# A change to a kernel

A Trainium2 kernel in raw Bass for eight cores. Each change is traced through the code before it is run; then its result is given, and at the end why.

## The inputs

From the reference program:

~~~python
D_MODEL = 1024
BATCH = 16
SEQ = 2048
DEPTH = 2
N_MIXERS = 2
GRID_W = 64
RMS_EPS = 1e-6
GN_EPS = 1e-6
ROPE_THETA = 10000.0
RET_HEADS = 4
RET_QK_DIM = D_MODEL // RET_HEADS
RET_V_DIM = 2 * RET_QK_DIM
RET_CHUNK = 128
RET_QK_W = RET_HEADS * RET_QK_DIM
RET_V_W = RET_HEADS * RET_V_DIM
RET_IN_W = 2 * RET_QK_W + 2 * RET_V_W
ATTN_HEAD_DIM = 128
ATTN_Q_HEADS = D_MODEL // ATTN_HEAD_DIM
ATTN_KV_HEADS = 2
ATTN_GROUP = ATTN_Q_HEADS // ATTN_KV_HEADS
ATTN_IN_W = (ATTN_Q_HEADS + 2 * ATTN_KV_HEADS) * ATTN_HEAD_DIM
Q_BLOCK = 128
D_FF = 4 * D_MODEL
N_RET_LAYERS = (DEPTH + 1) // 2
N_ATTN_LAYERS = DEPTH // 2
kernel_name = "hybrid_retention_gqa_axial_encoder"
def setup_inputs(seed: int = 0) -> dict:
    key = jax.random.key(seed)
    ks = jax.random.split(key, 16)
    f32 = jnp.float32
    def w(k, shape, fan_in):
        return jax.random.normal(k, shape, f32) * (fan_in ** -0.5)
    def gain(k, shape):
        return 1.0 + 0.05 * jax.random.normal(k, shape, f32)
    base = jnp.log(-jnp.log(1.0 - 2.0 ** (-5.0 - jnp.arange(RET_HEADS, dtype=f32))))
    return {
        "x": jax.random.normal(ks[0], (BATCH, SEQ, D_MODEL), f32),
        "norm_mix": gain(ks[1], (DEPTH, D_MODEL)),
        "norm_mlp": gain(ks[2], (DEPTH, D_MODEL)),
        "mlp_w1": w(ks[3], (DEPTH, D_MODEL, D_FF), D_MODEL),
        "mlp_w2": w(ks[4], (DEPTH, D_FF, D_MODEL), D_FF),
        "ret_w_in": w(ks[5], (N_RET_LAYERS, D_MODEL, RET_IN_W), D_MODEL),
        "ret_w_out": w(ks[6], (N_RET_LAYERS, RET_V_W, D_MODEL), RET_V_W),
        "ret_decay_fwd": base[None, :] + 0.05 * jax.random.normal(ks[7], (N_RET_LAYERS, RET_HEADS), f32),
        "ret_decay_bwd": base[None, :] + 0.05 * jax.random.normal(ks[8], (N_RET_LAYERS, RET_HEADS), f32),
        "attn_w_in": w(ks[9], (N_ATTN_LAYERS, D_MODEL, ATTN_IN_W), D_MODEL),
        "attn_w_out": w(ks[10], (N_ATTN_LAYERS, D_MODEL, D_MODEL), D_MODEL),
        "attn_q_norm": gain(ks[11], (N_ATTN_LAYERS, ATTN_HEAD_DIM)),
        "attn_k_norm": gain(ks[12], (N_ATTN_LAYERS, ATTN_HEAD_DIM)),
        "final_norm": gain(ks[13], (D_MODEL,)),
    }
~~~

## The kernel

This version passes the check below. Parts that the changes do not touch are left out, as marked.

~~~python
import contextlib
import numpy as np
import concourse.bass as bass
import concourse.mybir as mybir
from concourse.bass_utils import run_bass_kernel_spmd
F32 = mybir.dt.float32
BF16 = mybir.dt.bfloat16
AF = mybir.ActivationFunctionType
ALU = mybir.AluOpType
AX = mybir.AxisListType
NCORES = 8
D = 1024
SEQ = 2048
NSEQ = 2
KB = 1024
NCT = 2 * 256 + 256 + 256 + 4 + 128
NRING = 6
R0 = 64 * KB
# ... lines 19 to 47 left out
def build():
# ... lines 49 to 59 left out
    gains_d = din("gains", [5, 128, D])
    qkg_d = din("qkg", [128, 256])
    dec_d = din("dec", [128, 8])
    cosr_d = din("cos_r", [128, SEQ])
    sinr_d = din("sin_r", [128, SEQ])
    cosa_d = din("cos_a", [SEQ, 64])
    sina_d = din("sin_a", [SEQ, 64])
    y_d = nc.dram_tensor("y", [NSEQ, SEQ, D], F32, kind="ExternalOutput").ap()
    yg_d = nc.dram_tensor("yg_scr", [SEQ, 2048], BF16, kind="Internal").ap()
    xn_d = nc.dram_tensor("xn_scr", [SEQ, D], BF16, kind="Internal").ap()
    at_d = nc.dram_tensor("at_scr", [SEQ, 512], F32, kind="Internal").ap()
    with contextlib.ExitStack() as es:
        def zone(name, nbytes):
            return es.enter_context(nc.sbuf_tensor("sb_" + name, [128, nbytes // 4], F32))
        Mz = zone("M", R0 + 47360)
        uTz = zone("uT", 32 * KB)
        ringz = zone("ring", NRING * 8 * KB)
        Uz = zone("U", 4 * KB)
        Gz = zone("G", 8 * KB)
        Cz = zone("C", 4 * (NCT - 128))
        stz = zone("st", 1280)
        ps = es.enter_context(nc.psum_tensor("psall", [128, 8, 512], F32))
        def view(z, off, dims, dt):
            n = int(np.prod(dims)) * (4 if dt == F32 else 2)
            ap = z[:, off // 4:(off + n) // 4]
            if dt == BF16:
                ap = ap.bitcast(BF16)
            if len(dims) == 2:
                ap = ap.rearrange("p (a b) -> p a b", a=dims[0])
            elif len(dims) == 3:
                ap = ap.rearrange("p (a b c) -> p a b c", a=dims[0], b=dims[1])
            elif len(dims) == 4:
                ap = ap.rearrange("p (a b c d) -> p a b c d", a=dims[0], b=dims[1], c=dims[2])
            return ap
        def M(off, dims, dt):
            return view(Mz, off, dims, dt)
        X = M(0, [16, D], F32)
        uT = view(uTz, 0, [8, SEQ], BF16)
        U = view(Uz, 0, [2, D], BF16)
        G = view(Gz, 0, [2, D], F32)
        CT = view(Cz, 0, [NCT - 128], F32)
        T_ij, T_up, T_dn = CT[:, 0:512], CT[:, 512:768], CT[:, 768:1024]
        ident = view(stz, 0, [128], BF16)
        lg = view(stz, 256, [8], F32)
        gc = view(stz, 288, [8], F32)
        epsv = view(stz, 320, [1], F32)
        onev = view(stz, 324, [1], F32)
        zcol = view(stz, 328, [2, 4], F32)
        ssn = view(stz, 360, [16], F32)
        rsn = view(stz, 424, [16], F32)
        gst = view(stz, 488, [2, 2, 6], F32)
        gmv = view(stz, 584, [2, 2, 2], F32)
        grs = view(stz, 616, [2, 2], F32)
        gnm = view(stz, 632, [2, 2], F32)
        kss = view(stz, 888, [2, 2, 2], F32)
        qss = view(stz, 664, [2, 8], F32)
        rden = view(stz, 728, [2, 2, 2], F32)
        ssx = view(stz, 760, [16], F32)
        rsx = view(stz, 824, [16], F32)
        tid = M(R0 + 40 * KB, [128], F32)
        XS0 = M(16 * KB, [8, D], F32)
        U0 = M(48 * KB, [6, D], BF16)
        CS = M(0, [2, SEQ], F32)
        SB = M(16 * KB, [7, 2, 512], BF16)
        KZF = M(30 * KB, [14, 256], BF16)
        KZB = M(37 * KB, [2, 2, 256], BF16)
        SF = M(39 * KB, [2, 2, 512], BF16)
        ADT = M(43 * KB, [2, 512], BF16)
        QX = M(45 * KB, [2, 2, 2, 256], BF16)
        YGN = M(49 * KB, [4, 512], BF16)
        DTB = [M(53 * KB, [512], F32), M(57 * KB, [512], F32)]
        XIB = [M(55 * KB, [2, 256], F32), M(59 * KB, [2, 256], F32)]
        qT = M(R0, [2, SEQ], BF16)
        kT = M(R0 + 8 * KB, [2, SEQ], BF16)
        vR = M(R0 + 16 * KB, [16, 512], BF16)
        TF = [M(R0 + (32 + 2 * i) * KB, [512], F32) for i in range(7)]
        SG = [TF[0], TF[1], TF[2], TF[6]]
        YL = [M(i * 4 * KB, [16, 128], BF16) for i in (2, 3, 4, 5)] + [
            M(R0 + i * 4 * KB, [16, 128], BF16) for i in range(4)]
        h1 = M(R0, [8, SEQ], BF16)
# ... lines 140 to 146 stand in the diff
        Aq = M(R0 + 8 * KB, [2, 8, 128], F32)
        Bq = M(R0 + 16 * KB, [8, 128], F32)
        QR = M(R0 + 20 * KB, [2, 8, 128], BF16)
        PT = M(R0 + 24 * KB, [3, 1024], BF16)
        ON = M(R0 + 30 * KB, [2, 4, 128], BF16)
        va = M(R0 + 32 * KB, [16, 2, 130], BF16)
        Ak = [M(R0 + 41216, [2, 2, 128], F32), M(R0 + 24 * KB, [2, 2, 128], F32)]
        Bk = [M(R0 + 43264, [2, 2, 128], F32), M(R0 + 26 * KB, [2, 2, 128], F32)]
        KR = M(R0 + 45312, [2, 2, 2, 128], BF16)
        SQ = view(Gz, 0, [D], BF16)
        TK = view(Cz, 0, [2, 2, 128], F32)
        TQ = view(Cz, 2048, [2, 2, 128], F32)
        def ring_cols(slot):
            return view(ringz, slot * 8 * KB, [8, 512], BF16)
        def ring_rows(slot):
            return view(ringz, slot * 8 * KB, [4, D], BF16)
        def P(b):
            return ps[:, b, :]
        def P2(b):
            return ps[:, b:b + 2, :].rearrange("p a b -> p (a b)")
        def Pb(b):
            return ps[:, b, :].bitcast(BF16)
        def sem(name):
            return es.enter_context(nc.semaphore(name))
        p_tr, p_v, p_qk, p_kt, p_sb, p_sf, p_sc, p_y, p_g, p_o, p_h, p_w2, p_kv, p_q, p_s, p_av, p_op = [
            sem("p_" + n) for n in "tr v qk kt sb sf sc y g o h w2 kv q s av op".split()]
        a_rs, a_v, a_kz, a_yn, a_sg, a_gr, a_relu, a_exp, a_kv, a_qsq, a_krs, a_qrs, a_hc, a_lg, a_x, a_lo = [
            sem("a_" + n) for n in "rs v kz yn sg gr relu exp kv qsq krs qrs hc lg x lo".split()]
        d_c, d_ut, d_u, d_rope, d_sb, d_sf, d_adt, d_bn, d_nm, d_gt, d_add, d_h, d_kab, d_kss, d_qab, d_qss, d_ev, d_oadd, d_osq, \
            d_fin, d_x, d_hc, d_hz, d_va, d_lo = [sem("d_" + n) for n in (
# ... lines 177 to 184 stand in the diff
        m_g = [sem("m_g%d" % i) for i in range(2)]
        m_xs = [sem("m_xs%d" % i) for i in range(8)]
        m_xl = [sem("m_xl%d" % i) for i in range(8)]
# ... lines 188 to 193 stand in the diff
        m_qr = [sem("m_qr%d" % i) for i in range(2)]
        m_tq = [sem("m_tq%d" % i) for i in range(2)]
        m_on = [sem("m_on%d" % i) for i in range(2)]
        loads = weight_loads()
        slot_of, full_a, full_b = {}, {}, {}
        na, nb = [0] * NRING, [0] * NRING
        for i, ld in enumerate(loads):
            r = i % NRING
            na[r] += 16
            if ld[0] == "qk":
                nb[r] += 16
            slot_of[ld], full_a[ld], full_b[ld] = r, na[r], nb[r]
        def has_weights(e, ld):
            e.wait_ge(m_ring[slot_of[ld]], full_a[ld])
            if ld[0] == "qk":
                e.wait_ge(m_ringb[slot_of[ld]], full_b[ld])
        def last_use(ld):
            kind, s, k, i = ld
            return {"v": (p_v, 16 * (4 * s + k + 1)), "qk": (p_qk, 8 * (4 * s + k + 1)), "g": (p_g, 16 * (4 * s + k + 1)),
                    "ro": (p_o, 16 * (s + 1)), "w1": (p_h, 32 * (8 * s + k + 1)), "w2": (p_w2, 16 * (8 * s + k + 1)),
                    "kv": (p_kv, 8 * (s + 1)), "aq": (p_q, 32 * (s + 1)), "ao": (p_op, 32 * (s + 1))}[kind]
        def n_add(s, k, c):
            return 144 * s + 16 * k + c
        def n_u(s, k, c):
            return 48 * s + 16 * k + c
        def bank_v(c):
            return (4, 5, 6, 0)[c % 4]
        def bank_y(n):
            return (2, 3, 7)[n % 3]
        def u_ready(e, s, k, c):
            e.wait_ge(m_tu[c % 2], 16 * (n_u(s, k, c) // 2 + 1))
        def n_qx(hh, b):
            return 14 * hh + min(2 * b + 1, 14)
        def out_done(e, s, c):
            e.wait_ge(m_out[c % 8], 16 * (2 * s + c // 8 + 1))
        units = spare_units()
        unit_step = done_steps()
        units_at = {}
        for i, n in enumerate(unit_step):
            units_at.setdefault(n, []).append(i)
        unit_no = {u: i for i, u in enumerate(units)}
        tile_step = {(u[0], u[1]): unit_step[i] for i, u in enumerate(units) if u[2] == 1}
        def bank_of_unit(n):
            return (4 if n < 2 * Q_FIRST else 6) + n % 2
        def tensor_program(e):
            def mm(out, w, x, start, stop, shared=False):
                if shared:
                    return e.matmul(out, w, x, start=start, stop=stop, skip_group_check=True)
                return e.matmul(out, w, x, start=start, stop=stop)
            def first_transposes(c):
                b = (1, 2, 3, 7)[c % 4]
                e.wait_ge(d_u, c + 1)
                if c >= 4:
                    e.wait_ge(d_ut, c - 3)
                for k in range(8):
                    ins = e.transpose(Pb(b)[:, k * 128:(k + 1) * 128], U0[:, c % 6, k * 128:(k + 1) * 128], ident)
                ins.then_inc(p_tr, 1)
            def v_tile(s, h, c, w):
                hh = 4 * s + h
                if h == 0:
                    if s == 0:
                        e.wait_ge(d_ut, c + 1)
                    else:
                        e.wait_ge(m_xt[c % 4], 16 * (c // 4 + 1))
                if c >= 4:
                    e.wait_ge(a_v, 16 * hh + c - 3)
                elif h > 0 and c < 2:
                    e.wait_ge(d_sf, 14 * hh)
                elif h > 0 and c == 2:
                    e.wait_ge(d_adt, 8 * hh)
                elif h > 0:
                    e.wait_ge(d_gt, 16 * hh)
                elif s > 0:
                    e.wait_ge(d_add, 144)
                for k in range(8):
                    ins = mm(P(bank_v(c)), uT[:, k, c * 128:(c + 1) * 128], w[:, k, :], k == 0, k == 7)
                ins.then_inc(p_v, 1)
            def qk_unit(hh, tb, which, w):
                u = 8 * hh + 2 * (3 - tb) + (1 - which)
                b = 2 * (u % 2)
                if u % 8 >= 2:
                    e.wait_ge(d_rope, 2 * (u - 1))
                elif u % 8 == 0:
# ... lines 277 to 279 left out
                elif hh > 0:
# ... lines 281 to 289 left out
            def k_transposes(hh, b):
# ... lines 291 to 296 left out
                elif b == 6:
                    e.wait_ge(a_v, 16 * hh + 15)
                elif hh > 0:
# ... lines 300 to 419 left out
            def retention_out(s):
# ... lines 421 to 423 left out
                for c in range(16):
# ... lines 425 to 427 left out
                    elif c == 1:
# ... lines 429 to 438 left out
            def mlp_w1(s, l, q, t, w):
                base = 32 * (8 * s + 4 * l + q)
                order = t
                if q == 0:
                    for c in range(4 * t, 4 * t + 4):
                        u_ready(e, s, 2 * l, c)
# ... lines 445 to 493 left out
            def kv_pair(s, c):
# ... lines 495 to 499 left out
                u_ready(e, s, 1, c)
                u_ready(e, s, 1, c + 1)
# ... lines 502 to 612 left out
        def scalar_program(e):
# ... lines 614 to 622 left out
            def hc_make(h, hh):
                dtb, xib, z = DTB[h % 2], XIB[h % 2], zcol[:, h % 2, :]
                e.wait_ge(d_hc, 2 * hh + 1)
                if hh == 0 or hh == 4:
                    e.wait_ge(m_ct, 16 if hh == 0 else 32)
# ... lines 628 to 652 left out
            def retention_head(s, h):
# ... lines 654 to 693 left out
                def sg_first(n, b, i):
                    if 2 * b + i < 4:
                        e.wait_ge(g_rope, 16 * (hh + 1))
                    else:
                        e.wait_ge(g_yg, n - 3)
# ... lines 699 to 712 left out
                def normalised(b, i):
# ... lines 714 to 718 left out
                    else:
                        e.wait_ge(g_yg, n - 2)
# ... lines 721 to 753 left out
            def mlp(s, l):
                for q in range(4):
                    for t in range(4):
                        if q == 0 and t == 0:
                            if l == 0:
                                e.wait_ge(p_o, 16 * (s + 1))
                                e.wait_ge(g_yg, 64 * (s + 1))
# ... lines 761 to 782 left out
            def kv_pair(s, c):
# ... lines 784 to 791 left out
                if c == 0:
                    e.wait_ge(d_va, 1 + s)
                    e.wait_ge(g_h, 64 * (2 * s + 1))
                    if s == 0:
                        e.wait_ge(d_x, 16)
                        e.wait_ge(m_ux, 256)
# ... lines 798 to 845 left out
            e.wait_ge(m_dec, 16)
# ... lines 847 to 857 left out
        def vector_program(e):
# ... lines 859 to 870 left out
            def hc_make(h, hh):
                dtb, z = DTB[h % 2], zcol[:, h % 2, :]
                if hh == 0 or hh == 4:
                    e.wait_ge(m_ct, 16 if hh == 0 else 32)
# ... lines 875 to 877 left out
                e.wait_ge(g_yg, 16 * hh)
# ... lines 879 to 888 left out
            def rope_unit(hh, tb, which):
# ... lines 890 to 893 left out
                if u == 0 or u == 32:
                    e.wait_ge(m_cos, 16 * (u // 32 + 1))
                    e.wait_ge(m_sin, 16 * (u // 32 + 1))
                if u % 8 == 0:
                    e.wait_ge(d_hc, 2 * hh + 2)
                    e.wait_ge(g_yg, 16 * hh)
# ... lines 900 to 942 left out
            def retention_head(s, h):
                hh = 4 * s + h
                if hh == 0:
# ... lines 946 to 952 left out
                    e.wait_ge(m_dec, 16)
# ... lines 954 to 1002 left out
            def next_x_scale(c):
                e.wait_ge(a_x, c + 1)
                if c > 0:
                    e.wait_ge(m_ux, 16 * c)
# ... lines 1007 to 1061 left out
            def kv_products(s, c):
# ... lines 1063 to 1066 left out
                e.wait_ge(m_tk, 16 * (n + 1))
# ... lines 1068 to 1132 left out
            e.wait_ge(m_id, 16)
# ... lines 1134 to 1148 left out
        def gpsimd_program(e):
            issued = [0]
            def load_weights(n=1):
                for _ in range(n):
                    i = issued[0]
                    if i >= len(loads):
                        return
                    issued[0] += 1
                    ld = loads[i]
                    kind, s, k, j = ld
                    if i >= NRING:
                        done, of = last_use(loads[i - NRING])
                        e.wait_ge(done, of)
                    r = i % NRING
                    l, q = k // 4, k % 4
                    def cols(w, at):
                        return w[:, at:at + 512].rearrange("(k p) n -> p k n", p=128)
                    def rows(w, at):
                        return w[at:at + 512, :].rearrange("(k p) n -> p k n", p=128)
                    if kind == "qk":
                        buf = ring_cols(r)
                        src = wr_in.rearrange("(k p) n -> p k n", p=128)
                        e.dma_start(out=buf[:, :, 256:512], in_=src[:, :, 1024 + k * 256:1280 + k * 256]).then_inc(m_ringb[r], 16)
                        e.dma_start(out=buf[:, :, 0:256], in_=src[:, :, k * 256:(k + 1) * 256]).then_inc(m_ring[r], 16)
                    elif kind in ("v", "g"):
                        at = (2048 if kind == "v" else 4096) + k * 512
                        e.dma_start(out=ring_cols(r), in_=cols(wr_in, at)).then_inc(m_ring[r], 16)
                    elif kind == "ro":
                        e.dma_start(out=ring_rows(r), in_=rows(wr_out, j * 512)).then_inc(m_ring[r], 16)
                    elif kind == "w1":
                        e.dma_start(out=ring_cols(r), in_=cols(w1_d[l], q * 1024 + j * 512)).then_inc(m_ring[r], 16)
                    elif kind == "w2":
                        e.dma_start(out=ring_rows(r), in_=rows(w2_d[l], q * 1024 + j * 512)).then_inc(m_ring[r], 16)
                    elif kind == "kv":
                        e.dma_start(out=ring_cols(r), in_=cols(wa_in, 1024)).then_inc(m_ring[r], 16)
                    elif kind == "aq":
                        e.dma_start(out=ring_cols(r), in_=cols(wa_in, j * 512)).then_inc(m_ring[r], 16)
                    else:
                        e.dma_start(out=ring_rows(r), in_=rows(wa_out, j * 512)).then_inc(m_ring[r], 16)
            def rope_unit(hh, tb, which):
                u = 8 * hh + 2 * (3 - tb) + (1 - which)
                dst = kT if which else qT
                for half in range(2):
                    n = 2 * u + half
                    f0, f1 = TF[2 * (n % 3)], TF[2 * (n % 3) + 1]
                    e.wait_ge(d_rope, n + 1)
                    e.tensor_tensor(dst[:, half, tb * 512:(tb + 1) * 512], f0, f1,
                                    op=ALU.subtract if half == 0 else ALU.add).then_inc(g_rope, 1)
            def q_decayed(h, hh, b):
                xib = XIB[h % 2]
                if b == 0:
                    e.wait_ge(g_rope, 16 * (hh + 1))
                    e.wait_ge(a_hc, hh + 1)
                if b >= 2:
                    e.wait_ge(p_y, 16 * hh + 2 * (b - 2) + 2)
                for d in (1, 0):
                    if (d == 0 and b > 0) or (d == 1 and b < 7):
                        e.tensor_tensor(QX[:, b % 2, d, :, :], qT[:, :, b * 256:(b + 1) * 256],
                                        xib[:, d, :].unsqueeze(1).to_broadcast([128, 2, 256]), op=ALU.mult).then_inc(g_qx, 1)
            def gated_y(hh, b, i):
                n = 16 * hh + 2 * b + i
                e.wait_ge(a_yn, n + 1)
                e.wait_ge(d_gt, n + 1)
                if n >= 4:
                    e.wait_ge(m_yg[n % 4], 16 * (n // 4))
                e.tensor_tensor(YGN[:, n % 4, :], TF[3 + n % 3], SG[n % 4], op=ALU.mult).then_inc(g_yg, 1)
            def retention_head(s, h):
                hh = 4 * s + h
                if hh > 0:
                    load_weights()
                for tb in (3, 2, 1, 0):
                    rope_unit(hh, tb, 1)
                    rope_unit(hh, tb, 0)
                if hh == 0:
                    load_weights()
                if hh == 4:
                    for o in (11, 12, 13):
                        out_done(e, 0, o)
                q_decayed(h, hh, 0)
                load_weights()
                for b in range(8):
                    if b > 0:
                        gated_y(hh, b - 1, 0)
                        gated_y(hh, b - 1, 1)
                    if b < 7:
                        q_decayed(h, hh, b + 1)
                gated_y(hh, 7, 0)
                gated_y(hh, 7, 1)
                load_weights()
            def relu_square(s, l, q, t, m):
                n = 32 * (8 * s + 4 * l + q) + 8 * t + m
                if l == 1 and q == 0 and (t, m) == (2, 7):
                    e.wait_ge(m_on[0], 256 * (s + 1))
                    e.wait_ge(m_on[1], 256 * (s + 1))
                e.wait_ge(a_relu, n + 1)
                e.tensor_tensor(h1[:, m, t * 512:(t + 1) * 512], RL[1], RL[1], op=ALU.mult).then_inc(g_h, 1)
            def attention_tables():
                e.wait_ge(m_qkg, 16)
                for i in range(8):
# ... lines 1248 to 1261 stand in the diff
            def mlp(s, l):
                for q in range(4):
                    for t in range(4):
                        for m in range(1, 8, 2):
                            relu_square(s, l, q, t, m)
                    if l == 1 and q == 0:
                        load_weights(2)
                    if l == 0 and q == 3:
                        for c in range(0, 12, 2):
                            kv_rotate(s, c)
                            kv_scale(s, c)
                            if c == 4:
                                load_weights(2)
                    else:
                        load_weights(4)
            def kv_rotate(s, c):
                n = 8 * s + c // 2
                e.wait_ge(d_kab, n + 1)
                a, b = Ak[c // 14], Bk[c // 14]
                e.tensor_tensor(a[:, :, :, 0:64], a[:, :, :, 0:64], b[:, :, :, 64:128], op=ALU.subtract).then_inc(g_k, 1)
                e.tensor_tensor(a[:, :, :, 64:128], a[:, :, :, 64:128], b[:, :, :, 0:64], op=ALU.add).then_inc(g_k, 1)
            def kv_scale(s, c):
                n = 8 * s + c // 2
                e.wait_ge(a_krs, n + 1)
                e.wait_ge(g_k, 2 * n + 2)
                e.tensor_tensor(KR[:, (c // 2) % 2, :, :, :], Ak[c // 14],
                                kss[:, n % 2, :, :].unsqueeze(3).to_broadcast([128, 2, 2, 128]),
                                op=ALU.mult).then_inc(g_kr, 1)
            def q_rotate(s, c):
                n = 16 * s + c
                a = Aq[:, c % 2, :, :]
                e.wait_ge(d_qab, 2 * n + 2)
                e.tensor_tensor(a[:, :, 0:64], a[:, :, 0:64], Bq[:, :, 64:128], op=ALU.subtract)
                e.tensor_tensor(a[:, :, 64:128], a[:, :, 64:128], Bq[:, :, 0:64], op=ALU.add).then_inc(g_q, 1)
            def q_scale(s, c):
                n = 16 * s + c
                e.wait_ge(a_qrs, n + 1)
                e.wait_ge(g_q, n + 1)
                e.tensor_tensor(QR[:, c % 2, :, :], Aq[:, c % 2, :, :],
                                qss[:, c % 2, :].unsqueeze(2).to_broadcast([128, 8, 128]), op=ALU.mult).then_inc(g_qr, 1)
            def attention(s):
                for c in range(Q_FIRST):
                    q_rotate(s, c)
                    q_scale(s, c)
                    if c < 2:
                        kv_rotate(s, 12 + 2 * c)
                        kv_scale(s, 12 + 2 * c)
                load_weights(3)
                for c in range(Q_FIRST, 16):
                    q_rotate(s, c)
                    q_scale(s, c)
                load_weights(2)
            load_weights()
            e.wait_ge(m_xs[4], 16)
            load_weights()
            e.wait_ge(m_xs[2], 32)
            load_weights()
            e.wait_ge(m_xs[7], 32)
            load_weights(3)
# ... lines 1321 to 1328 stand in the diff
                mlp(s, 1)
        def sync_program(e):
            def gain(s, i):
                e.dma_start(out=G[:, GS[s][i], :], in_=gains_d[i]).then_inc(m_g[GS[s][i]], 16)
            def rotary_tables(s):
                if s > 0:
                    for o in range(4):
                        out_done(e, 0, o)
                e.dma_start(out=CS[:, 0, :], in_=cosr_d).then_inc(m_cos, 16)
                e.dma_start(out=CS[:, 1, :], in_=sinr_d).then_inc(m_sin, 16)
            def constants():
                e.dma_start(out=CT, in_=ctab_d[:, 0:NCT - 128]).then_inc(m_ct, 16)
            def store_y(hh, h, c):
                n = 16 * hh + c
                e.wait_ge(g_yg, n + 1)
                e.dma_start(out=yg_d[c * 128:(c + 1) * 128, h * 512:(h + 1) * 512], in_=YGN[:, n % 4, :]).then_inc(m_yg[n % 4], 16)
            def load_y(s, c):
                yl = c if c < 4 else 4 + c % 4
                if c == 0:
                    e.wait_ge(d_rope, 64 * (s + 1))
                if c == 2:
                    e.wait_ge(p_y, 64 * s + 56)
                if c == 4:
                    e.wait_ge(p_y, 64 * (s + 1))
                if c >= 8:
                    e.wait_ge(p_o, 16 * s + c - 3)
                e.wait_ge(m_yg[c % 4], 16 * (4 * (4 * s + 3) + c // 4 + 1))
                e.dma_start_transpose(out=YL[yl], in_=yg_d[c * 128:(c + 1) * 128, :]).then_inc(m_yl[yl], 16)
            def load_x(s, c):
                if 2 <= c < 6:
                    e.wait_ge(p_o, 16 * s + c - 1)
                if c == 6:
                    e.wait_ge(p_y, 64 * (s + 1))
                if c == 12:
                    for i in range(4):
                        e.wait_ge(m_yg[i], 16 * (16 * s + 16))
                if c >= 8:
                    e.wait_ge(m_xl[c % 8], 16 * (2 * s + 1))
                e.dma_start(out=X[:, c, :], in_=x_d[s, c * 128:(c + 1) * 128, :]).then_inc(m_xl[c % 8], 16)
            def transpose_u(s, k, c):
                n = n_u(s, k, c)
                e.wait_ge(d_u, 16 + n + 1)
                e.dma_start_transpose(out=uT[:, :, c * 128:(c + 1) * 128], in_=U[:, c % 2, :]).then_inc(m_tu[c % 2], 16)
            def retention(s):
                for h in range(4):
                    hh = 4 * s + h
                    for c in range(16):
                        store_y(hh, h, c)
                        if h == 3 and c == 3:
                            load_y(s, 0)
                            load_x(s, 0)
                        if h == 3 and c == 5:
                            load_y(s, 1)
                            load_x(s, 1)
                        if h == 3 and c in (9, 11):
                            load_y(s, 2 if c == 9 else 3)
# ... lines 1385 to 1410 stand in the diff
                if half == 0:
                    e.dma_start(out=QKG.rearrange("p a b -> p (a b)"), in_=qkg_d).then_inc(m_qkg, 16)
                else:
                    e.wait_ge(g_at, 4)
                e.dma_start(out=CSA[:, 0, :, :], in_=cosa_d[rows, :].rearrange("(c p) f -> p c f", p=128)).then_inc(m_csa, 16)
                e.dma_start(out=CSA[:, 1, :, :], in_=sina_d[rows, :].rearrange("(c p) f -> p c f", p=128)).then_inc(m_csb, 16)
# ... lines 1417 to 1426 stand in the diff
            def next_x_out(c):
                e.wait_ge(d_x, c + 1)
                e.dma_start(out=xn_d[c * 128:(c + 1) * 128, :], in_=UX).then_inc(m_ux, 16)
            def next_u(c):
                if c == 0:
                    e.wait_ge(p_h, 256)
                    e.wait_ge(m_ux, 16 * 16)
                if c >= 4:
                    e.wait_ge(m_xt[c % 4], 16 * (c // 4))
                e.dma_start_transpose(out=uT[:, :, c * 128:(c + 1) * 128], in_=xn_d[c * 128:(c + 1) * 128, :]
# ... lines 1437 to 1442 stand in the diff
                        next_x_out(c)
                        if c + 2 < 16:
                            next_x(c + 2)
                elif l == 0:
                    gain(s, 2)
                else:
                    for c in range(12, 16):
                        transpose_u(s, 2, c)
                    gain(s, 4)
                    if s == 0:
                        constants()
                        gain(1, 1)
                if l == 1 and s == 0:
                    for c in range(8):
                        next_u(c)
                if l == 0:
                    table_k(s, 0)
                    table_q(s, 0)
                    table_q(s, 1)
                for c in range(16):
                    if l == 0:
                        transpose_u(s, 1, c)
                        if c >= 4 and c % 2 == 0:
                            table_k(s, c - 2)
                            transpose_k(s, c - 4)
                    else:
                        if s == 0 and c < 8:
                            next_u(c + 8)
                        e.wait_ge(d_fin, 16 * s + c + 1)
                        if c >= 8:
                            out_done(e, s, c - 8)
                        e.dma_start(out=y_d[s, c * 128:(c + 1) * 128, :], in_=X[:, c, :]).then_inc(m_out[c % 8], 16)
            def table_k(s, c):
                n = 8 * s + c // 2
                if c > 0:
                    e.wait_ge(d_kab, n)
                elif s > 0:
                    e.wait_ge(d_hc, 16)
                    e.wait_ge(a_hc, 8)
# ... lines 1482 to 1488 stand in the diff
                if c >= 2:
                    e.wait_ge(d_qab, 32 * s + 2 * c - 2)
                e.dma_start(out=TQ[:, c % 2, :, :], in_=at_d[c * 128:(c + 1) * 128, 0:256].rearrange("p (a f) -> p a f", a=2)
                            ).then_inc(m_tq[c % 2], 16)
            def transpose_k(s, c):
                n = 8 * s + c // 2
                e.wait_ge(g_kr, n + 1)
                for j in range(2):
                    e.dma_start_transpose(out=kTa[:, :, (c + j) * 128:(c + j + 1) * 128],
                                          in_=KR[:, (c // 2) % 2, j, :, :].rearrange("p h d -> p (h d)")
                                          ).then_inc(m_kr[2 * ((c // 2) % 2) + j], 16)
            def transpose_q(s, c):
                e.wait_ge(g_qr, 16 * s + c + 1)
                e.wait_ge(p_kv, 8 * s + c // 2 + 1)
                e.dma_start_transpose(out=uT[:, :, c * 128:(c + 1) * 128],
                                      in_=QR[:, c % 2, :, :].rearrange("p h d -> p (h d)")).then_inc(m_qr[c % 2], 16)
            def transpose_o(s, hq):
                qb, h = hq // 8, hq % 8
                e.wait_ge(d_ev, 2 * (32 * s + hq) + 2)
                e.dma_start_transpose(out=uT[:, h, qb * 512:(qb + 1) * 512].rearrange("p (a q) -> p a q", a=4),
                                      in_=ON[:, hq % 2, :, :].rearrange("p a d -> p (a d)")).then_inc(m_on[hq % 2], 16)
            def attention(s):
                gain(s, 3)
                for c in range(Q_FIRST):
                    table_q(s, c + 2)
                    transpose_q(s, c)
                    if c == 0:
                        table_k(s, 14)
                    if c < 2:
                        transpose_k(s, 12 + 2 * c)
                for n in range(STEPS + 1):
                    if n % 8 == 0 and n > 0:
                        transpose_o(s, n // 8 - 1)
                    for c in range(Q_FIRST, 16):
                        if tile_step["q", c] + 10 == n:
                            transpose_q(s, c)
                            if c + 2 < 16:
                                table_q(s, c + 2)
                    for c in range(12):
                        if tile_step["o", c] + 10 == n:
                            transpose_u(s, 2, c)
                for c in range(12):
                    if tile_step["o", c] + 10 > STEPS:
                        transpose_u(s, 2, c)
            e.dma_start(out=tid, in_=ctab_d[:, NCT - 128:NCT]).then_inc(m_id, 16)
            e.dma_start(out=lg, in_=dec_d).then_inc(m_dec, 16)
            for c in range(16):
                if c == 1:
                    gain(0, 0)
                if c >= 8:
                    e.wait_ge(d_u, c - 7)
                e.dma_start(out=XS0[:, c % 8, :], in_=x_d[0, c * 128:(c + 1) * 128, :]).then_inc(m_xs[c % 8], 16)
            constants()
            for s in range(NSEQ):
                rotary_tables(s)
                retention(s)
                retention_out(s)
                mlp(s, 0)
                attention(s)
                mlp(s, 1)
            for c in range(8):
                e.wait_ge(m_out[c], 32 * NSEQ)
        with nc.Block() as block:
            @block.tensor
            def _(e):
                tensor_program(e)
            @block.scalar
            def _(e):
                scalar_program(e)
            @block.vector
            def _(e):
                vector_program(e)
            @block.gpsimd
            def _(e):
                gpsimd_program(e)
            @block.sync
            def _(e):
                sync_program(e)
    return nc
def _rope_tables(seq, rot_dim):
# ... lines 1569 to 1575 left out
    return np.cos(ang).astype(np.float32), np.sin(ang).astype(np.float32)
# ... lines 1577 to 1590 left out
def make_in_maps(inputs, nseq=NSEQ, ncores=NCORES):
# ... lines 1592 to 1598 left out
    common = {
# ... lines 1600 to 1603 left out
        "qkg": f(np.broadcast_to(np.concatenate([f(inputs["attn_q_norm"][0]), f(inputs["attn_k_norm"][0])])[None, :], (128, 256))),
        "dec": f(np.broadcast_to(np.concatenate([f(inputs["ret_decay_fwd"][0]), f(inputs["ret_decay_bwd"][0])])[None, :], (128, 8))),
# ... lines 1606 to 1622 left out
~~~

## The check

Each version is built for the chip and then run in the instruction-level simulator with its race detector on. The run must end, and the outputs must be finite and agree with the reference within bounds. A version can fail by a data race, a semaphore race, a deadlock, NaN or inf, wrong values, a read of memory that it has not written, or a refusal by the build. The simulator fills memory that was never written with NaN and refuses most reads of bytes that still belong to an earlier tile.

## Change 1, to the kernel above

~~~diff
--- before.py
+++ after.py
@@ -140,7 +140,7 @@
         RL = [M(R0 + 32 * KB, [512], F32), M(R0 + 34 * KB, [512], F32)]
         QKG = M(R0 + 36 * KB, [4, 64], F32)
         CSA = M(R0 + 37 * KB, [2, 8, 64], F32)
-        TQA = M(R0 + 41 * KB, [2, 2, 2, 128], F32)
+        TQA = [M(R0 + 41 * KB, [2, 2, 2, 128], F32), view(Uz, 0, [2, 2, 2, 128], F32)]
         XS = M(R0 + 36 * KB, [2, D], F32)
         UX = M(R0 + 44 * KB, [D], BF16)
         kTa = M(R0, [2, SEQ], BF16)
@@ -177,8 +177,8 @@
                 "c ut u rope sb sf adt bn nm gt add h kab kss qab qss ev oadd osq fin x hc hz va lo").split()]
         g_rope, g_qx, g_yg, g_h, g_k, g_kr, g_q, g_qr, g_at = [
             sem("g_" + n) for n in "rope qx yg h k kr q qr at".split()]
-        m_id, m_dec, m_ct, m_cos, m_sin, m_qkg, m_csa, m_atw, m_tk, m_ux = [
-            sem("m_" + n) for n in "id dec ct cos sin qkg csa atw tk ux".split()]
+        m_id, m_dec, m_ct, m_cos, m_sin, m_qkg, m_csa, m_tk, m_ux = [
+            sem("m_" + n) for n in "id dec ct cos sin qkg csa tk ux".split()]
         m_csb = sem("m_csb")
         m_ring = [sem("m_ring%d" % i) for i in range(NRING)]
         m_ringb = [sem("m_ringb%d" % i) for i in range(NRING)]
@@ -188,6 +188,7 @@
         m_out = [sem("m_out%d" % i) for i in range(8)]
         m_yg = [sem("m_yg%d" % i) for i in range(4)]
         m_yl = [sem("m_yl%d" % i) for i in range(8)]
+        m_atw = [sem("m_atw%d" % i) for i in range(2)]
         m_tu = [sem("m_tu%d" % i) for i in range(2)]
         m_xt = [sem("m_xt%d" % i) for i in range(4)]
         m_kr = [sem("m_kr%d" % i) for i in range(4)]
@@ -1248,14 +1249,17 @@
                     if i % 4 == 0:
                         e.wait_ge(m_csa, 16 * (i // 4 + 1))
                         e.wait_ge(m_csb, 16 * (i // 4 + 1))
-                    if i > 0:
-                        e.wait_ge(m_atw, 16 * i)
+                    if i == 1:
+                        u_ready(e, 0, 0, 14)
+                        u_ready(e, 0, 0, 15)
+                    if i >= 2:
+                        e.wait_ge(m_atw[i % 2], 16 * (i // 2))
                     c = 2 * (i % 4)
                     for w in range(2):
                         for m in range(2):
                             gv = QKG[:, 2 * m:2 * m + 2, :]
                             ins = e.tensor_tensor(
-                                TQA[:, :, m, w, :].rearrange("p a (b c) -> p a b c", c=64),
+                                TQA[i % 2][:, :, m, w, :].rearrange("p a (b c) -> p a b c", c=64),
                                 CSA[:, w, c:c + 2, :].unsqueeze(2).to_broadcast([128, 2, 2, 64]),
                                 gv.unsqueeze(1).to_broadcast([128, 2, 2, 64]), op=ALU.mult)
                     ins.then_inc(g_at, 1)
@@ -1321,8 +1325,6 @@
             for s in range(NSEQ):
                 for h in range(4):
                     retention_head(s, h)
-                if s == 0:
-                    attention_tables()
                 load_weights(4)
                 mlp(s, 0)
                 attention(s)
@@ -1385,26 +1387,18 @@
                     if h == 0 and s == 0:
                         gain(s, 1)
             def retention_out(s):
-                for c in range(4, 8):
-                    load_y(s, c)
-                load_x(s, 6)
-                load_x(s, 7)
+                load_y(s, 4)
                 for c in range(17):
                     if c < 4:
                         load_x(s, c + 2)
                     if c > 0:
                         transpose_u(s, 0, c - 1)
-                    if c + 8 < 16:
-                        load_x(s, c + 8)
-                    if 8 <= c + 4 < 16:
+                    if c < 3:
+                        load_y(s, c + 5)
+                    if 2 <= c < 12:
+                        load_x(s, c + 4)
+                    if 4 <= c < 12:
                         load_y(s, c + 4)
-                    if s == 0 and c == 0:
-                        e.wait_ge(g_yg, 64)
-                        tables_in(0)
-                    if s == 0 and 3 <= c < 11:
-                        tables_out(c - 3)
-                    if s == 0 and c == 6:
-                        tables_in(1)
                 gain(s, 2) if s == 0 else None
             def tables_in(half):
                 rows = slice(half * 1024, (half + 1) * 1024)
@@ -1417,10 +1411,12 @@
             def tables_out(i):
                 e.wait_ge(g_at, i + 1)
                 e.dma_start(out=at_d[i * 256:(i + 1) * 256, :].rearrange("(c p) f -> p c f", p=128),
-                            in_=TQA.rearrange("p a b c d -> p a (b c d)")).then_inc(m_atw, 16)
+                            in_=TQA[i % 2].rearrange("p a b c d -> p a (b c d)")).then_inc(m_atw[i % 2], 16)
             def next_x(c):
                 if c == 0:
-                    e.wait_ge(m_atw, 16 * 8)
+                    e.wait_ge(g_at, 8)
+                if c == 1:
+                    e.wait_ge(m_atw[0], 16 * 4)
                 if c >= 2:
                     e.wait_ge(d_x, c - 1)
                 e.dma_start(out=XS[:, c % 2, :], in_=x_d[1, c * 128:(c + 1) * 128, :]).then_inc(m_xs[c % 2], 16)
@@ -1437,6 +1433,12 @@
                                       ).then_inc(m_xt[c % 4], 16)
             def mlp(s, l):
                 if s == 0 and l == 0:
+                    e.wait_ge(g_yg, 64)
+                    tables_in(0)
+                    for i in range(8):
+                        tables_out(i)
+                        if i == 3:
+                            tables_in(1)
                     next_x(0)
                     next_x(1)
                     for c in range(16):
@@ -1482,7 +1484,8 @@
                 else:
                     e.wait_ge(d_hc, 8)
                     e.wait_ge(a_hc, 4)
-                    e.wait_ge(m_atw, 16 * 8)
+                    e.wait_ge(m_atw[0], 16 * 4)
+                    e.wait_ge(m_atw[1], 16 * 4)
                 e.dma_start(out=TK, in_=at_d[c * 128:(c + 2) * 128, 256:512].rearrange("(c p) (a f) -> p c a f", p=128, a=2)
                             ).then_inc(m_tk, 16)
             def table_q(s, c):
~~~

### Trace

1. The diff in order.
 - Hunk 140: `TQA` becomes a list of two buffers. `TQA[0]` stays at R0+41 KB; `TQA[1]` is a view at offset 0 of `Uz`, the zone of `U`.
 - Hunk 177: the single semaphore `m_atw` is dropped from the list.
 - Hunk 188: `m_atw` returns as a list of two.
 - Hunk 1248: in `attention_tables` (gpsimd) the wait on `m_atw` becomes `u_ready` of tiles 14 and 15 at i = 1 and `m_atw[i % 2]` at i >= 2; the product goes to `TQA[i % 2]`.
 - Hunk 1321: in the gpsimd main loop `if s == 0: attention_tables()` is removed.
 - Hunk 1385: `retention_out` (sync) reorders `load_y` and `load_x` and drops the `tables_in` and `tables_out` calls.
 - Hunk 1411: `tables_out` uses `TQA[i % 2]` and `m_atw[i % 2]`; `next_x` waits `g_at` 8 and, for c = 1, `m_atw[0]` 64.
 - Hunk 1433: sync `mlp(0, 0)` gains the `g_yg` wait, `tables_in(0)`, eight `tables_out`, and `tables_in(1)` after i = 3.
 - Hunk 1482: `table_k` waits both `m_atw` semaphores at 64.

2. Sizes. [2, 2, 2, 128] in F32 is 1024 elements, 4096 bytes. `Uz` is 4 KB, so the view fits exactly. `TQA[0]` covers R0+41 KB to R0+45 KB. `Mz` has R0+47360 bytes, so it is in bounds, and no zone grows. The operands of the `tensor_tensor` are all in SBUF, which is legal on GpSimd.

3. Semaphore counts. i = 0, 2, 4, 6 put four stores of 16 on `m_atw[0]`, and the odd ones four on `m_atw[1]`; both end at 64. Writing at i = 2 needs `m_atw[0]` >= 16, one store; i = 7 needs `m_atw[1]` >= 48, three stores. Each slot has one store in flight before its next write, so no partial counts from two transfers mix. The final waits of 64 agree.

4. Reordered loads in `retention_out`, s = 0.
 - Before the loop: `load_y(4)`, which waits `p_y` 64.
 - c = 0: `load_x(2)` waits `p_o` >= 1, then `load_y(5)`.
 - c = 1: `load_x(3)` waits `p_o` >= 2, `transpose_u(0, 0, 0)`, `load_y(6)`.
 - c = 2: `load_x(4)` waits `p_o` >= 3, `transpose_u` of 1, `load_y(7)`, `load_x(6)`.
 - c = 4: `transpose_u` of 3, `load_x(8)`, `load_y(8)`, which waits `p_o` >= 5.
 - c = 8: `load_x(12)`, which waits all four `m_yg`, then `load_y(12)`, which waits `p_o` >= 9.
 - c = 11: `load_x(15)` and `load_y(15)`, with `p_o` >= 12.
 Could a `p_o` wait need a tile that is queued later on sync? `p_o` >= 3 needs tiles up to 2, loaded in `retention`; `p_o` >= 5 needs tile 4, loaded before the loop; `p_o` >= 12 needs tile 11, loaded at c = 7. By these counts no cycle arises. `load_y` 4 to 15 and `load_x` 6 to 15 are each issued once. The tensor's own waits in `retention_out` are left out and are not guessed at.

5. Could an X load now land on live bytes? `load_x(6)` keeps its `p_y` wait of 64, and the later tiles follow it on the same queue, so that wait still stands before each. `load_x(12)` keeps its `m_yg` waits, which cover `YGN` at 49 KB in X tile 12. The order 6, 7, 8, ... is ascending as before. That closes the question for the printed accesses.

6. The tables on sync. `mlp(0, 0)` first waits `g_yg` 64, reached once the four heads of sequence 0 have issued 16 products each. Then `tables_in(0)` is issued: `m_qkg`, `m_csa` and `m_csb` are incremented. Then comes `tables_out(0)`, whose first line is `e.wait_ge(g_at, i + 1)`, here `g_at` >= 1.

7. Who raises `g_at`? The only incrementing line is `ins.then_inc(g_at, 1)` inside `attention_tables`. That function is local to `gpsimd_program`, so only code of that program can call it. Question: did the call move to another place when the hunk at 1321 removed it?
 - `retention_head`: `load_weights`, `rope_unit`, `q_decayed`, `gated_y`, `out_done`. No call.
 - `mlp`: `relu_square`, `load_weights`, `kv_rotate`, `kv_scale`. No call.
 - `attention`: `q_rotate`, `q_scale`, `kv_rotate`, `kv_scale`, `load_weights`. No call.
 - `relu_square` and the small helpers: no call.
 - The prologue: `load_weights` and waits on `m_xs`. No call.
 - The main loop after the diff: four `retention_head`, `load_weights(4)`, `mlp(s, 0)`, `attention(s)`, `mlp(s, 1)`.
 The hunk headers settle whether an unseen hunk hides one: the offset after hunk 1248 is old + 4, and the next hunk goes from 1321 to 1325, so nothing else changed between them. The whole gpsimd program is printed between the listing and the diff. Hence `attention_tables` is defined and never run, and `g_at` stays 0.

8. Consequence on sync. `tables_out(0)` waits for `g_at` >= 1 with `g_at` = 0 for ever. Behind it on the sync queue stand `tables_in(1)` (which itself waits `g_at` 4), `next_x(0)` (waits `g_at` 8), `table_k`, `table_q` and every `transpose_u(0, 1, c)`. The Trainium skill says the engines have their own instruction streams and meet only through semaphores, so the other engines run on until they need sync.

9. How far the others get. GpSimd goes on to `mlp(0, 0)` and its `relu_square` steps; the first MLP reads the u tiles transposed in `retention_out`, so it can progress. The tensor engine's `kv_pair` then has `u_ready(e, 0, 1, 0)`, which needs a `m_tu[0]` increment from `transpose_u(0, 1, 0)`, behind the blocked wait. GpSimd's `kv_rotate` needs `d_kab`; the vector `kv_products` waits `m_tk` >= 16 from `table_k`, also behind it. Nothing on those paths can raise `g_at`, since no instruction does.

10. Is anything met earlier? The new shared storage between `TQA[1]` and `U` is never written by the tables in this version, because the function is not emitted, and the store of `TQA[1]` is never reached, so no race or unwritten read arises there. The `u_ready` waits added at i = 1 are likewise never emitted. The slot counts of step 3 are sound but idle. With nothing met earlier, a static wait without an incrementer is the first failure on every schedule.

11. Forecast. The reordered loads close on their `p_o`, `p_y` and `m_yg` waits. The removed call leaves `g_at` without any producer while sync waits for 1, then 4, then 8. That is certain on every schedule, with the weaker doubt only over left-out tensor waits, which would also end in a hang. The version is expected to hang in sync's `mlp(0, 0)`.

Verdict before the run: it deadlocks (chance of passing: 3 in 100).

### Result

The version deadlocked.

~~~text
DeadlockException: Deadlock detected!
simulate(): machine quiescent with 5 timeline(s) still parked — deadlock:
  Core 0: SP is stuck at I-37942 (EventSemaphore, just before kernel.py:1413): g_at (Sem166) is 0 and must be >= 1. Nothing found on this core adds to it.
  Core 0: PL is stuck at I-36265 (EventSemaphore, just before kernel.py:1245): a_relu (Sem123) is 40 and must be >= 42. ACT I-25698 (Activation, kernel.py:754) would add 1, but comes 8 instructions after I-25690, where ACT is stuck; 471 more instructions would add to it.
  Core 0: DVE is stuck at I-32200 (EventSemaphore, just before kernel.py:1003): a_relu (Sem123) is 40 and must be >= 41. ACT I-25698 (Activation, kernel.py:754) would add 1, but comes 8 instructions after I-25690, where ACT is stuck; 471 more instructions would add to it.
  Core 0: PE is stuck at I-4407 (EventSemaphore, just before kernel.py:243): a_relu (Sem123) is 40 and must be >= 41. ACT I-25698 (Activation, kernel.py:754) would add 1, but comes 8 instructions after I-25690, where ACT is stuck; 471 more instructions would add to it.
  Core 0: ACT is stuck at I-25690 (EventSemaphore, just before kernel.py:651): m_xs0 (Sem191) is 32 and must be >= 48. SP I-37962 (DMACopy, kernel.py:1422) would add 16, but comes 20 instructions after I-37942, where SP is stuck; 7 more instructions would add to it.
~~~

## Trying a fix

Step 7 found this: SP needs `g_at` (Sem166) >= 1 and has 0, because `attention_tables` is never called. ACT's `m_xs0` wait, 32 against 48, is the consequence. The repair restores the call and guards `UX` and `U` against unfinished stores 6 and 7.

~~~diff
--- before.py
+++ after.py
@@ -1327,4 +1327,6 @@
                     retention_head(s, h)
                 load_weights(4)
+                if s == 0:
+                    attention_tables()
                 mlp(s, 0)
                 attention(s)
@@ -1416,6 +1418,6 @@
                 if c == 0:
                     e.wait_ge(g_at, 8)
-                if c == 1:
                     e.wait_ge(m_atw[0], 16 * 4)
+                    e.wait_ge(m_atw[1], 16 * 4)
                 if c >= 2:
                     e.wait_ge(d_x, c - 1)
~~~

Eight products raise `g_at` to 8. The preceding loads wait only for `p_o` 16, which sync's tables do not block. Both `m_atw` counts reach 64 before `next_x(0)`, so later writes to `UX` and `U` follow stores 6 and 7. No storage is added. The remaining risk is an ordering in left-out readers or writers of `U`, or the reordered loads in `retention_out`, which the first fault may hide; both look sound in printed lines. Chance of passing: 84 in 100.

The patched version passed the check.

The run confirms that the restored call ends the hang; it was not run on a chip. "Eight products" should read eight increments: each round issues four products. That the loads before the call wait only for `p_o` 16 rests on the left-out load order, and the guards on left-out writers. No run tested the `m_atw` waits alone. They add order, holding `next_x(0)` for both stores. `UX` starts at R0+44 KB, inside the last KB of `TQA[0]`, so it needs store 6 to be done before the first write of `UX`.

## Why change 1 failed

The rule comes from the code and the message: a wait on a count that no instruction raises never ends. Before the change, the gpsimd loop called `attention_tables()` for sequence 0 while sync issued the matching `tables_in` and `tables_out` inside `retention_out`.

A chip would hang as well: the hang page of the Trainium skill lists unsatisfiable semaphore waits among its usual causes. Not run there.

The trace in hindsight. The forecast was right. Step 7 decided it: the gpsimd program is fully printed and holds no call.

Step 9 is false in the place: "The tensor engine's `kv_pair` then has `u_ready(e, 0, 1, 0)`". PE stops earlier, on `a_relu` in the first MLP, because ACT waits for `m_xs0`. That ACT wait lies in left-out lines. The same step's `kv_rotate` and `kv_products` are not reached either: PL and DVE stop on `a_relu` in the first MLP too.

Step 5 is slightly off: "`YGN` at 49 KB in X tile 12". It runs from 49 to 53 KB, so into tile 13 too, which is loaded later behind the same waits.

The failing run settles the doubt over left-out tensor waits for sequence 0: it passed `retention_out(0)` with its reordered loads. It left `TQA[1]` over `U` untested; the patched version ran it in the simulator, with both `m_atw` waits held before `next_x(0)`.

To carry over. When a change moves a handshake to a new place on one engine, check that the other engine's side is still called, not just still defined: list every call that raises the awaited semaphore.
